# A change to a kernel

A Trainium2 kernel in raw Bass. Each change is traced through the code before it is run; then its result is given, and at the end why.

## The inputs

From the reference program:

~~~python
D_MODEL = 1024
BATCH = 1
SEQ = 256
DEPTH = 1
MEM_LEN = 256
ROPE_THETA = 500000.0
EPS = 1e-6
NEG = -1e30
Q_BLOCK = 128
N_BRANCH = 3
BRANCH_WIDTH = 512
A_HEADS = 8
A_HEAD_DIM = 64
A_ROT = A_HEAD_DIM // 4
IDX_HEADS = 8
IDX_DIM = 64
IDX_ROT = IDX_DIM // 4
TOPK_MAX = 256
B_HEADS = 8
B_NOPE = 64
B_ROPE = 32
B_VDIM = 64
B_QK = B_NOPE + B_ROPE
B_Q_RANK = 384
B_KV_RANK = 256
M_HEADS = 4
M_HEAD_DIM = 128
SPLITS = (
    A_HEADS * A_HEAD_DIM,
    A_HEADS * A_HEAD_DIM,
    A_HEADS * A_HEAD_DIM,
    IDX_HEADS * IDX_DIM,
    IDX_DIM,
    IDX_HEADS,
    BRANCH_WIDTH,
    B_Q_RANK,
    B_KV_RANK,
    B_ROPE,
    BRANCH_WIDTH,
    M_HEADS * M_HEAD_DIM,
    BRANCH_WIDTH,
    N_BRANCH * D_MODEL,
)
D_IN = (4 * A_HEADS * A_HEAD_DIM + IDX_DIM + IDX_HEADS + BRANCH_WIDTH
        + B_Q_RANK + B_KV_RANK + B_ROPE + BRANCH_WIDTH
        + M_HEADS * M_HEAD_DIM + BRANCH_WIDTH + N_BRANCH * D_MODEL)
CHUNK = 64
DA_HEADS = 4
DA_QK_DIM = D_MODEL // 16
def setup_inputs(seed=0):
    out = dict(first_inputs(seed))
    for name, value in second_inputs(seed + 1).items():
        if name != "x":
            out[name + "_2"] = value
    return out
def setup_inputs(seed=0):
    import zlib
    import numpy as np
    out = dict(_drawn_inputs(seed))
    spreads = {}
    factors = {'g_qn_a': 4.446,
     'g_kn_a': 7.616,
     'g_cq': 5.809,
     'g_ckv': 5.054,
     'g_qn_b': 5.232,
     'g_kn_b': 5.168,
     'g_mem': 8.0,
     'g_qn_m': 6.777,
     'g_kn_m': 7.871,
     'da_out_norm_2': 2.77,
     'norm_cross_2': 8.0,
     'norm_mem_2': 4.029,
     'cross_q_norm_2': 8.0,
     'cross_k_norm_2': 5.317,
     'b_group_2': 28.64,
     'b_expert_2': 29.377,
     'gla_out_norm_2': 4.15,
     'norm_ffn_2': 8.0}
    for name, (base, spread) in spreads.items():
        noise = np.random.default_rng([zlib.crc32(name.encode()), seed]).standard_normal(out[name].shape)
        drawn = base * np.exp(spread * noise) if base else spread * noise
        out[name] = __import__('jax').numpy.asarray(drawn.astype(out[name].dtype))
    for name, factor in factors.items():
        out[name] = (out[name] * factor).astype(out[name].dtype)
    return out
~~~

## The kernel

This version passes the check below. Parts that the changes do not touch are left out, as marked.

~~~python
import math
from contextlib import ExitStack
import numpy as np
import concourse.bass as bass
from concourse import mybir
F32 = mybir.dt.float32
I32 = mybir.dt.int32
BF16 = mybir.dt.bfloat16
U32 = mybir.dt.uint32
ALU = mybir.AluOpType
ACT = mybir.ActivationFunctionType
AX_X = mybir.AxisListType.X
P = 128
D = 1024
S = 256
TT = S // P
KD = D // P
EPS = 1e-6
NEG = -1e30
TAKEN = -3e38
# ... lines 21 to 23 left out
N_EXPERTS = 32
# ... lines 25 to 27 left out
GROUP = 4
CAP = 128 // GROUP
GROUPS = N_EXPERTS // GROUP
LAM_INIT = 0.8 - 0.6 * math.exp(0.0)
RSQRT_SEED = float(0x5F3759DF)
SLOT = KD * 512
RING = 4
# ... lines 35 to 41 stand in the diff
    with ctx:
        def sb(name, cols, dt=F32, parts=P):
            return ctx.enter_context(nc.sbuf_tensor(name, [parts, cols], dt))
        def sem(name):
            return ctx.enter_context(nc.semaphore(name))
# ... lines 47 to 49 left out
        ZT = BIG1[:, 0:3072]
        PT = BIG1[:, 3072:4096]
        X = BIG1[:, 4096:6144]
# ... lines 53 to 56 left out
        XT = BIG2[:, 3328:5376]
        R1 = sb("R1", TT * D)
        R2 = sb("R2", KD * S)
        R4 = sb("R4", 1536)
        R5 = sb("R5", 4096)
        SQE = sb("SQE", SLOT)
        ident = sb("ident", P)
# ... lines 64 to 74 stand in the diff
        GB = sb("GB", GB_N)
        pos_i = sb("pos_i", TT, I32)
        trig = PJ[:, 7936:8128]
        iota_i = trig[:, 0:64].bitcast(I32)
# ... lines 79 to 85 stand in the diff
        GR = EX[0:GC_N, 512:640]
        ROT = PT[:, 0:512]
# ... lines 88 to 90 left out
        RS = sb("RS", 32)
        SMALL = sb("SMALL", 80)
        FLAG = sb("FLAG", 1, I32)
        slots = [ring[:, i * SLOT:(i + 1) * SLOT] for i in range(RING)] + [PJ[:, 0:SLOT], PJ[:, SLOT:2 * SLOT]]
        def v2(t, n=D):
            return t[:, 0:TT * n].rearrange("p (t n) -> p t n", t=TT)
        def kt(ap, k):
            return ap.rearrange("p (k s) -> p k s", k=k)
        X3, R1v, R3v = v2(X), v2(R1), v2(R3)
        ZTv = v2(ZT)
        XT3, R2T = kt(XT[:, :], KD), kt(R2[:, :], KD)
# ... lines 102 to 109 left out
        KT4 = kt(R5[:, 2048:3072], 4)
        KIT = R5[:, 2048:2304]
# ... lines 112 to 118 stand in the diff
        KEN = PJ[:, 6656:7680].rearrange("p (c n d) -> p c n d", c=2, n=4)
        ATT = R5[:, 3072:4096].rearrange("p (t h q) -> p t h q", t=TT, h=4)
# ... lines 121 to 134 left out
        def rt(c, *dims):
            n = int(np.prod(dims))
            ap = RT[:, c:c + n]
# ... lines 138 to 149 stand in the diff
        M_pick, M_gpick = (R3[:, 768 + i * 256:1024 + i * 256].rearrange("p (t n) -> p t n", t=TT) for i in range(2))
        spare = [R5[:, :], SQE[:, :], BIG2[:, 1280:5376], BIG1[:, 2048:6144]]
        OUT = v2(R1)
        ACC = [ctx.enter_context(nc.psum_tensor(f"ACC{i}", [P, 1024], F32)) for i in range(2)]
        AUX = [ctx.enter_context(nc.psum_tensor(f"AUX{i}", [P, 512], F32)) for i in range(4)]
# ... lines 155 to 161 left out
        consts_ready = sem("consts_ready")
# ... lines 163 to 169 left out
        rows_squared = sem("rows_squared")
        mem_scaled = sem("mem_scaled")
        rows_normed = sem("rows_normed")
# ... lines 173 to 187 left out
        decay_a = sem("decay_a")
        decay_e = sem("decay_e")
# ... lines 190 to 204 stand in the diff
        moe_input = sem("moe_input")
        moe_gate = sem("moe_gate")
# ... lines 207 to 228 left out
        router_landed = sem("router_landed")
# ... lines 230 to 281 left out
        def slot_of(name):
            c = chunk_at[name]
            width = chunks[c][1]
            k = SLOT // width
            return slots[c % RING][:, 0:k * width].rearrange("p (k n) -> p k n", k=k)
        acc_no, aux_no, aux_uses, last_job = {}, {}, [0] * 4, {}
        def wait_full(eng, key):
            if key in acc_no:
                n = acc_no[key]
                eng.wait_ge(acc_full[n % 2], n // 2 + 1)
                return ACC[n % 2]
            b, n = aux_no[key]
            eng.wait_ge(aux_full[b], n + 1)
            return AUX[b]
        def wait_drained(eng, key):
            if key in acc_no:
                n = acc_no[key]
                eng.wait_ge(acc_free[n % 2], n // 2 + 1)
            else:
                b, n = aux_no[key]
                eng.wait_ge(aux_free[b], n + 1)
        def free_sem(key):
            return acc_free[acc_no[key] % 2] if key in acc_no else aux_free[aux_no[key][0]]
# ... lines 305 to 312 left out
        first_unit, n_units = {}, 0
# ... lines 314 to 322 left out
        jobs = {}
        for t in range(TT):
# ... lines 325 to 334 left out
            jobs["km", t] = [R1v[:, t, 128 * j:128 * j + 128] for j in range(4)]
            jobs["dq", t] = [DQ[:, t, 128 * j:128 * j + 128] for j in range(4)]
# ... lines 337 to 343 stand in the diff
        for t in range(TT):
            jobs["mix", t, 0] = [MIXA[:, t, 128 * j:128 * j + 128] for j in range(4)]
            jobs["mix", t, 1] = [MIXG[:, t, 128 * j:128 * j + 128] for j in range(4)]
# ... lines 347 to 358 stand in the diff
                  (GF[:, :], A["norm_ffn_2"][0].rearrange("(p k) -> p k", k=KD))]
# ... lines 360 to 368 left out
        def _(pe):
            def acc(key):
                n = len(acc_no)
                acc_no[key] = n
                if n >= 2:
                    pe.wait_ge(acc_free[n % 2], n // 2)
                return ACC[n % 2], acc_full[n % 2]
            def aux(b, key):
                n = aux_uses[b]
                aux_uses[b] += 1
                aux_no[key] = (b, n)
                if n:
                    pe.wait_ge(aux_free[b], n)
                return AUX[b], aux_full[b]
            def wait_chunk(name):
                c = chunk_at[name]
                pe.wait_ge(slot_landed[c % RING], landed_value[c])
            def project(name, lhs, k=KD, a=0, width=512, key=None, between=None):
                wait_chunk(name)
                bank, full = acc(key or name)
# ... lines 389 to 427 left out
            def turn(b, key):
                bank, full = aux(b, key)
                for j, src in enumerate(jobs[key]):
                    mm = nc.tensor.transpose(bank[0:src.shape[1], j * P:(j + 1) * P], src, ident[:, :])
                mm.then_inc(full, 1)
            def turn_rows(name, n, tiles=range(TT), spread=2):
                for t in tiles:
                    pe.wait_ge(rows_normed, 2 * n + t + 1)
                    for g in range(2):
                        turn(spread * t + g, (name, t, g))
            def wait_turned(name, tiles=range(TT)):
                for t in tiles:
                    for g in range(2):
                        wait_drained(pe, (name, t, g))
# ... lines 442 to 662 left out
            for t in range(TT):
                bank, full = aux(3, ("gla", t))
                for h in range(4):
# ... lines 666 to 668 left out
                    for c in range(2):
                        if 2 * t + c:
                            mm = nc.tensor.matmul(bank[64 * c:64 * c + 64, h * P:(h + 1) * P],
                                                  QLZ[:, h, t * P + 64 * c:t * P + 64 * c + 64],
                                                  ST[:, 2 * t + c - 1, h // 2, :], start=False, stop=(c == 1),
                                                  skip_group_check=True)
# ... lines 675 to 710 left out
            for t in range(TT):
                for g in range(2):
                    turn(2 * t + g, ("xk", t, g))
# ... lines 714 to 770 stand in the diff
                return stream[n % STREAM]
# ... lines 772 to 792 stand in the diff
                mm.then_inc(moe_turned, 1)
# ... lines 794 to 798 left out
                w = [kt(wait_weights(g, 2, e), 4) for e in range(GROUP)]
# ... lines 800 to 806 left out
                for h in range(2):
                    pe.wait_ge(moe_out[h], g + 1)
                    for t in range(TT):
                        nc.tensor.matmul(ACC[t][:, h * 512:(h + 1) * 512], M_place[:, t * P:(t + 1) * P],
                                         M_o[:, h * 512:(h + 1) * 512], start=False, stop=False, skip_group_check=True)
# ... lines 812 to 823 stand in the diff
                with pe.Fori(0, N_EXPERTS) as e:
                    for s in range(3):
                        pe.wait_ge(all_landed[s], e * 16 + 16)
                    for t in range(TT):
# ... lines 828 to 839 left out
                        for k in range(4):
                            for h in range(2):
                                mm = nc.tensor.matmul(ACC[t][:, h * 512:(h + 1) * 512], M_hidt[:, k, :],
                                                      all_down[:, k, h * 512:(h + 1) * 512], start=False, stop=False,
                                                      skip_group_check=True)
                        mm.then_inc(all_added, 1)
            for t in range(TT):
                for h in range(2):
                    mm = nc.tensor.matmul(ACC[t][:, h * 512:(h + 1) * 512], zeros[:, 0:64].bitcast(BF16),
                                          causal[:, :].bitcast(BF16), start=False, stop=True, skip_group_check=True)
            mm.then_inc(y_done, 1)
        @block.sync
        def _(sp):
            sp.dma_start(R1v, rows(A["mem"])).then_inc(mem_landed, 16)
            for dst, src in gains:
                sp.dma_start(dst, src).then_inc(gains_landed, 16)
            for c, (name, width, parts) in enumerate(chunks):
                if c >= RING:
                    wait_full(sp, last_job[chunks[c - RING][0]])
                for first, src in parts:
                    k, n = src.shape[1], src.shape[2]
                    dst = slot_of(name)[:, 0:k, first:first + n]
                    sp.dma_start(dst, src).then_inc(slot_landed[c % RING], 16)
                if c == 0:
                    sp.dma_start(X3, rows(A["x"])).then_inc(x_landed, 16)
                if c == RING - 1:
                    for dst, src in small:
                        sp.dma_start(dst, src, allow_slow_non_contiguous=dst.dtype == I32).then_inc(small_landed, 16)
                if name == "wout0":
                    wait_full(sp, ("merged", 1, 1))
                    wait_full(sp, ("merged", 1, 0))
# ... lines 871 to 878 stand in the diff
                        n = load_no(g, kind, e)
                        if n in (2, 3):
                            wait_full(sp, last_job[f"wcq{n - 2}"])
                        elif n == 4:
# ... lines 883 to 891 stand in the diff
                        sp.dma_start(stream[n % STREAM], w[g * GROUP + e].rearrange("(p k) n -> p (k n)", p=P)).then_inc(
                            moe_landed[n % STREAM], 16)
            sp.wait_ge(flag_ready, 1)
            fullest = sp.value_load(FLAG[0:1, 0:1])
            with sp.If(fullest > CAP):
                sp.wait_ge(moe_down, GROUPS)
                for w, dst, landed in ((WG, all_gates[0], 0), (WU, all_gates[1], 1), (WD, all_down, 2)):
                    sp.dma_start(dst, w[0].rearrange("(p k) n -> p k n", p=P)).then_inc(all_landed[landed], 16)
# ... lines 900 to 911 left out
        def _(pool):
            steps = [0]
            def link(ins):
                steps[0] += 1
                ins.then_inc(pool_steps, 1)
                pool.wait_ge(pool_steps, steps[0])
# ... lines 918 to 920 left out
            g.memset(past[:, :], 1.0)
# ... lines 922 to 927 stand in the diff
            link(g.iota(iota_i[:, :], pattern=[[1, 64]], base=0, channel_multiplier=0))
            g.tensor_copy(iota[:, :], iota_i[:, :])
            g.affine_select(out=ident[:, :], in_=ident[:, :], compare_op=ALU.not_equal, fill=1.0, base=0,
# ... lines 931 to 935 left out
            g.affine_select(out=future[:, :], in_=future[:, :], compare_op=ALU.is_gt, fill=0.0, base=0,
                            pattern=[[-1, P]], channel_multiplier=1)
# ... lines 938 to 946 stand in the diff
                tab = [trig[:, c + 16 * t:c + 16 * t + 16].rearrange("p (d s) -> p d s", s=step)[:, :, 0]
                       .unsqueeze(1).unsqueeze(1).broadcast_to([P, groups, 2, half]) for c in (160, 128)]
# ... lines 949 to 986 left out
            g.memset(causal[0:64, 192:256], NEG).then_inc(pads_cleared, 1)
# ... lines 988 to 991 left out
            pool.wait_ge(decay_e, 1)
# ... lines 993 to 998 stand in the diff
            steps = [0]
            def link(ins):
                steps[0] += 1
                ins.then_inc(act_steps, 1)
                act.wait_ge(act_steps, steps[0])
            def square_rows(n, src, junk, ready, tiles=range(TT)):
                for r in ready:
                    wait_drained(act, r) if r in acc_no else act.wait_ge(*r)
                for t in tiles:
                    last = a_.activation(junk[:, t, :], src[:, t, :], ACT.Square, scale=D ** -0.5,
                                         accum_out=SMALL[:, 64 + t:65 + t])
                last.then_inc(rows_squared, 1)
# ... lines 1011 to 1023 left out
            def drain_turned(key, dst, n, rows_=P):
                t = key[1]
                drain(key, [(dst[0:rows_, :, t * P:(t + 1) * P],
                             lambda b: b[0:rows_, 0:n * P].rearrange("p (k q) -> p k q", k=n))])
# ... lines 1028 to 1199 left out
            for t in range(TT):
# ... lines 1201 to 1205 left out
                if t:
                    for k in range(TT):
                        for h in range(2):
                            drain_turned(("xk", k, h), CK8[:, 4 * h:4 * h + 4, :], 4)
# ... lines 1210 to 1217 stand in the diff
                act.wait_ge(moe_gate, g + 1)
                a_.activation(M_gated, AUX[2][:, :], ACT.Tanh, scale=0.5).then_inc(moe_tanh, 1)
                act.wait_ge(moe_picks_turned, g + 1)
                a_.activation(M_place, AUX[3][:, 0:256], ACT.Copy).then_inc(moe_picks_t, 1)
                act.wait_ge(moe_down, g + 1)
                for h in range(2):
                    a_.activation(M_o[:, h * 512:(h + 1) * 512], AUX[2 + h][:, :], ACT.Copy).then_inc(moe_out[h], 1)
            act.wait_ge(flag_ready, 1)
            fullest = act.value_load(FLAG[0:1, 0:1])
            with act.If(fullest > CAP):
                with act.Fori(0, N_EXPERTS * TT) as u:
                    act.wait_ge(all_gate, u + 1)
                    a_.activation(M_gated, AUX[0][:, :], ACT.Tanh, scale=0.5).then_inc(all_tanh, 1)
            act.wait_ge(y_done, 1)
            a_.activation(OUT[:, 1, :], ACC[1][:, :], ACT.Copy).then_inc(out_ready2, 1)
        @block.vector
        def _(dve):
            v = nc.vector
            steps = [0]
            def link(ins):
# ... lines 1238 to 1244 stand in the diff
                seed = v.tensor_scalar(y.bitcast(I32), NWI[:, 0:n], -1.0, RSQRT_SEED, ALU.mult, ALU.add)
                if n > 1:
                    link(seed)
                if n == 1:
                    link(v.tensor_scalar(a, x, -0.5, None, ALU.mult))
                for k in range(3):
                    if n == 1:
                        link(v.scalar_tensor_tensor(out=b, in0=y, scalar=y, in1=a, op0=ALU.mult, op1=ALU.mult))
# ... lines 1253 to 1260 stand in the diff
                for t in range(TT):
                    v.tensor_scalar(dst[:, t, :], src[:, t, :], RS[:, t:t + 1], None, ALU.mult).then_inc(rows_normed, 1)
            def norm_tile(t, src, dst, squared):
                dve.wait_ge(rows_squared, squared)
                rsqrt(1, SMALL[:, 64 + t:65 + t])
                v.tensor_scalar(dst[:, t, :], src[:, t, :], RS[:, 0:1], None, ALU.mult).then_inc(rows_normed, 1)
            def drain_rows(name, dst, gain, tiles=range(TT), table=GC):
                for t in tiles:
                    for h in range(2):
                        key = (name, t, h)
                        bank = wait_full(dve, key)
                        v.tensor_tensor(dst[:, 4 * h:4 * h + 4, t * P:(t + 1) * P],
                                        bank[:, :].rearrange("p (k q) -> p k q", k=4),
                                        table[:, gain + 4 * h:gain + 4 * h + 4].unsqueeze(2).broadcast_to([P, 4, P]),
                                        ALU.mult).then_inc(free_sem(key), 1)
# ... lines 1276 to 1293 left out
            def hv(ap, h):
                return ap.rearrange("p (h w) -> p h w", h=h)
# ... lines 1296 to 1309 left out
                ins.then_inc(free_sem(("S", u)), 1)
# ... lines 1311 to 1326 left out
                free = free_sem(("O", u))
# ... lines 1328 to 1582 left out
            def apply_cross(T, gain, drained=None):
                def go():
                    if drained:
                        wait_drained(dve, drained)
                    for h in range(T.shape[1] // 256):
                        head = T[:, 256 * h:256 * h + 256]
# ... lines 1589 to 1593 left out
            def add_tile(key, t):
                bank = wait_full(dve, (key, t))
                v.tensor_tensor(X3[:, t, :], bank[:, :], X3[:, t, :], ALU.add).then_inc(free_sem((key, t)), 1)
                wait_drained(dve, (key, t))
            for t in range(TT):
                add_tile("wo", t)
                norm_tile(t, X3, ZTv, 6 + t)
                drain_rows("x2", XT3, GC_CROSS, [t])
            for t in range(TT):
                for h in range(2):
# ... lines 1604 to 1677 stand in the diff
                picks(M_gpick, 0, g)
# ... lines 1679 to 1741 left out
~~~

## The check

Each version is built for the chip and then run in the instruction-level simulator with its race detector on. The run must end, and the outputs must be finite and agree with the reference within bounds. A version can fail by a data race, a semaphore race, a deadlock, NaN or inf, wrong values, a read of memory that it has not written, or a refusal by the build. The simulator fills memory that was never written with NaN and refuses most reads of bytes that still belong to an earlier tile. The race detector takes semaphore waits and drains, with what follows from them, as order. Queue order serves between TensorE's matmuls and transposes, except in the row-tile case below; on another engine it does not order a compute instruction's write after an earlier compute instruction's read, whatever the distance. It also counts as data races, when nothing orders them, two engines on one PSUM bank and 32-partition quadrant, reads included; two matmuls from different row tiles of one tiling mode into one bank and quadrant; and two Pool instructions in which different Q7 cores both read or both write the same 16 partitions, the cores being counted from each operand's start partition. A wait on an engine's compute instruction covers its earlier compute instructions. Most reads of SBUF or PSUM bytes last written under another tensor's name are refused, padding included.

## Change 1, to the kernel above

~~~diff
--- before.py
+++ after.py
@@ -35,7 +35,7 @@
 STREAM = 10
 IN_QA, IN_KI, IN_ZA, IN_CQ, IN_CKV, IN_ZB, IN_QM, IN_ZM, IN_GATES = 0, 2048, 2120, 2632, 3016, 3304, 3816, 4328, 4840
 PJ_QA, PJ_KA, PJ_VA, PJ_QI, PJ_KI, PJ_WI, PJ_CKV, PJ_KR, PJ_CQ, PJ_QM, PJ_W = 0, 512, 1024, 1536, 2048, 2112, 2120, 2376, 2408, 2792, 3304
-GC_NORM, GC_MEM, GC_MIX, GC_CROSS, GC_MEM2, GC_CQ, GC_CKV, GC_GATEB, GC_N = 0, 8, 16, 24, 32, 40, 43, 45, 47
+GC_NORM, GC_MEM, GC_MIX, GC_CROSS, GC_MEM2, GC_CQ, GC_CKV, GC_GATEB, GC_FFN, GC_N = 0, 8, 16, 24, 32, 40, 43, 45, 47, 55
 GB_A, GB_B, GB_M, GB_DA, GB_DAO, GB_GLAO, GB_X, GB_ROUTE, GB_LAM, GB_N = 0, 128, 320, 576, 704, 832, 960, 1472, 1508, 1764
 def two_block_layer(nc, A, out):
     ctx = ExitStack()
@@ -64,11 +64,11 @@
         causal = sb("causal", S)
         past = sb("past", P)
         future = sb("future", P)
-        before = sb("before", P)
+        before = sb("before", P, BF16)
+        ones_h = sb("ones_h", P, BF16)
         ones = sb("ones", P)
         zeros = sb("zeros", P)
         iota = sb("iota", 64)
-        pref = sb("pref", 16)
         freq = sb("freq", 16)
         GC = sb("GC", GC_N)
         GF = sb("GF", KD)
@@ -79,7 +79,7 @@
         GW = PJ[0:16, 7680:7936]
         GRT = R4[0:16, 0:S]
         WR = R4[:, 0:KD * 36]
-        RT = R4[:, 512:1056]
+        RT = R4[:, 512:1184]
         SQ = SQE[:, 0:2048]
         SME = SQE[:, 2048:4096]
         SM, EX = SME[:, 0:1024], SME[:, 1024:2048]
@@ -112,7 +112,6 @@
         QBT, KBT = kt(R5[:, 0:2048], 8), kt(R5[:, 2048:4096], 8)
         QMT, KMT = kt(R5[:, 0:1024], 4), kt(R5[:, 1024:2048], 4)
         IX3, SEL3 = v2(IX, S), v2(SEL, S)
-        R_sel = RT[:, 0:64].rearrange("p (t n) -> p t n", t=TT)
         DQ, DK, DV, GV, GG = (PJ[:, i * 1024:(i + 1) * 1024].rearrange("p (t n) -> p t n", t=TT) for i in range(5))
         KNZ, KPZ, QLZ = (kt(ZT[:, i * 1024:(i + 1) * 1024], 4) for i in range(3))
         QP, QN, KE = (kt(PJ[:, 5120 + i * 512:5632 + i * 512], 2) for i in range(3))
@@ -138,12 +137,14 @@
             if len(dims) == 2:
                 return ap.rearrange("p (t n) -> p t n", t=dims[0])
             return ap.rearrange("p (t g j) -> p t g j", t=dims[0], g=dims[1]) if len(dims) == 3 else ap
-        R_log, R_m, R_m1, R_m2 = rt(64, TT, 36), rt(136, TT), rt(138, TT), rt(140, TT)
-        R_w4, R_gs, R_w8, R_el = rt(144, TT, 4), rt(152, TT, 4), rt(160, TT, 8), rt(176, TT, 8)
-        R_s1, R_s2, R_big = rt(192, TT, 8), rt(208, TT, 8), rt(224, TT, 4, 8)
-        R_dif, R_dif4, R_dif2 = RT[:, 288:298], rt(288, TT, 4), rt(296, TT)
-        R_exp, R_exp4, R_exp2 = RT[:, 300:310], rt(300, TT, 4), rt(308, TT)
-        R_gate, R_rank, R_over = rt(320, TT, 34), rt(400, TT, 34), rt(480, TT, 32)
+        R_log, R_left, R_open = rt(0, TT, 40), rt(80, TT, 8), rt(96, TT, 4)
+        R_top, R_first, R_two = rt(104, TT, 8), rt(120, TT, 8), rt(136, TT, 8)
+        R_le, R_rest, R_rank = rt(152, TT, 32), rt(216, TT, 32), rt(280, TT, 32)
+        R_dif, R_exp = rt(344, TT, 37), rt(418, TT, 37)
+        R_den, R_full = rt(492, TT), rt(494, 1)
+        R_gate, R_over = rt(496, TT, 32), rt(560, TT, 32)
+        SELH = rt(624, TT, 16).bitcast(BF16)
+        R_rs = SMALL[:, 76:78]
         M_xt = kt(R1[:, 0:1024], KD)
         M_o, M_gated, M_hid = R2[:, 0:1024], R2[:, 1024:1536], R2[:, 1536:2048]
         M_hidt, M_place = kt(R3[:, 0:512], 4), R3[:, 512:768]
@@ -190,15 +191,19 @@
         gla_products = sem("gla_products")
         gla_padded = sem("gla_padded")
         mix_ready = sem("mix_ready")
-        route_work = sem("route_work")
+        router_scaled = sem("router_scaled")
         route_exp = sem("route_exp")
+        rows_out = sem("rows_out")
+        x3_squared = sem("x3_squared")
+        x3_scale = sem("x3_scale")
+        rows_scaled = sem("rows_scaled")
+        x3_summed = sem("x3_summed")
         route_ready = sem("route_ready")
-        rank_ready = sem("rank_ready")
         flag_ready = sem("flag_ready")
         dve_steps = sem("dve_steps")
         act_steps = sem("act_steps")
         pool_steps = sem("pool_steps")
-        x_in_sum = sem("x_in_sum")
+        x3_done = sem("x3_done")
         moe_landed = [sem(f"moe_landed{i}") for i in range(STREAM)]
         moe_picks = sem("moe_picks")
         moe_gathered = sem("moe_gathered")
@@ -337,7 +342,7 @@
             jobs["dk", t] = [DK[:, t, 128 * j:128 * j + 128] for j in range(4)]
             for g in range(2):
                 for name, view in (("mem", R1v), ("x0", ZTv), ("merged", R1v), ("mem2", R3v), ("x1", ZTv),
-                                   ("x2", ZTv), ("x3", ZTv), ("xq", v2(R2)), ("xk", R1v)):
+                                   ("x2", ZTv), ("x3", X3), ("all", ZTv), ("xq", v2(R2)), ("xk", R1v)):
                     jobs[name, t, g] = [view[:, t, 512 * g + 128 * j:512 * g + 128 * j + 128] for j in range(4)]
         MIXA = R4[:, 0:1024].rearrange("p (t n) -> p t n", t=TT)
         MIXG = GG
@@ -347,12 +352,12 @@
         gains = [(GR[r:r + n, :], A[name][0].rearrange("(k p) -> k p", p=P)) for name, r, n in (
             ("g_norm", GC_NORM, 8), ("g_mem", GC_MEM, 8), ("norm_mix_2", GC_MIX, 8), ("norm_cross_2", GC_CROSS, 8),
             ("norm_mem_2", GC_MEM2, 8), ("g_cq", GC_CQ, 3), ("g_ckv", GC_CKV, 2),
-            ("gla_gate_b_2", GC_GATEB, 2))]
+            ("gla_gate_b_2", GC_GATEB, 2), ("norm_ffn_2", GC_FFN, 8))]
         small = [(GB[:, c:c + n], A[name][0:1, :].broadcast_to([P, n])) for name, c, n in (
             ("g_qn_a", GB_A, 64), ("g_kn_a", GB_A + 64, 64), ("g_qn_b", GB_B, 96), ("g_kn_b", GB_B + 96, 96),
             ("g_qn_m", GB_M, 128), ("g_kn_m", GB_M + 128, 128), ("da_q_norm_2", GB_DA, 64), ("da_k_norm_2", GB_DA + 64, 64),
             ("da_out_norm_2", GB_DAO, 128), ("gla_out_norm_2", GB_GLAO, 128), ("cross_q_norm_2", GB_X, 256),
-            ("cross_k_norm_2", GB_X + 256, 256), ("b_group_2", GB_ROUTE, 4), ("b_expert_2", GB_ROUTE + 4, 32),
+            ("cross_k_norm_2", GB_X + 256, 256), ("b_expert_2", GB_ROUTE, 32), ("b_group_2", GB_ROUTE + 32, 4),
             ("lambda_q1_2", GB_LAM, 64), ("lambda_k1_2", GB_LAM + 64, 64), ("lambda_q2_2", GB_LAM + 128, 64),
             ("lambda_k2_2", GB_LAM + 192, 64))]
         small += [(pos_i[:, :], A["positions"][0].rearrange("(t p) -> p t", p=P)), (GW[:, :], A["gla_gate_w_2"][0]),
@@ -714,57 +719,84 @@
             turn_queries(1)
             wait_turned("xq")
             wait_turned("xk")
-            attend("C", 0, 4)
-            for t in range(TT):
-                bank, full = acc(("wco", t))
-                for head in range(4):
-                    if t == 0:
-                        if head < 3:
-                            attend("C", 4 + head, 5 + head)
-                        wait_drained(pe, ("O", first_unit["C"] + head))
-                    elif head == 2:
-                        turn_rows("x3", 4, [0])
-                    for h in range(2):
-                        wait_chunk(f"wco{h}")
-                        for i in (2 * head, 2 * head + 1):
-                            mm = nc.tensor.matmul(bank[:, h * 512:(h + 1) * 512], XT3[:, i, t * P:(t + 1) * P],
-                                                  slot_of(f"wco{h}")[:, i, :], start=(i == 0), stop=(i == KD - 1),
-                                                  skip_group_check=True)
+            def start_sum(t):
+                for h in range(2):
+                    wait_drained(pe, ("wcq", t, h))
+                for h in range(2):
+                    nc.tensor.matmul(ACC[t][:, h * 512:(h + 1) * 512], ident[:, :], X3[:, t, h * 512:(h + 1) * 512],
+                                     start=True, stop=False, skip_group_check=True)
+            WR3 = WR[:, :].rearrange("p (k n) -> p k n", k=KD)
+            def add_wco(t, h, ks):
+                wait_chunk(f"wco{h}")
+                for i in ks:
+                    mm = nc.tensor.matmul(ACC[t][:, h * 512:(h + 1) * 512], XT3[:, i, t * P:(t + 1) * P],
+                                          slot_of(f"wco{h}")[:, i, :], start=False, stop=False, skip_group_check=True)
+                return mm
+            def turn_x3(b, t, h):
+                pe.wait_ge(rows_out, 2 * t + h + 1)
+                turn(b, ("x3", t, h))
+            def score_experts(t):
+                bank, full = aux(3, ("router", t))
+                for i in range(KD):
+                    if i % 4 == 0:
+                        wait_drained(pe, ("x3", t, i // 4))
+                    mm = nc.tensor.matmul(bank[:, 0:36], R2T[:, i, t * P:(t + 1) * P], WR3[:, i, :],
+                                          start=(i == 0), stop=(i == KD - 1))
                 mm.then_inc(full, 1)
-            for h in range(2):
-                last_job[f"wco{h}"] = ("wco", 1)
-            pe.wait_ge(router_landed, 32)
-            bank, full = aux(2, "router")
-            WR3 = WR[:, :].rearrange("p (k n) -> p k n", k=KD)
-            def start_sum(t):
-                wait_drained(pe, ("wco", t))
-                for h in range(2):
-                    mm = nc.tensor.matmul(ACC[t][:, h * 512:(h + 1) * 512], ident[:, :], X3[:, t, h * 512:(h + 1) * 512],
-                                          start=True, stop=False, skip_group_check=True)
-                return mm
-            for t in range(TT):
+            def count_before(t):
+                pe.wait_ge(route_ready, t + 1)
+                bank, full = aux(3, ("ranks", t))
+                mm = nc.tensor.matmul(bank[:, 0:32], before[:, :], SELH[:, t, :], start=True, stop=(t == 0))
                 if t:
-                    start_sum(0)
-                    turn_rows("x3", 4, [1], spread=0)
-                wait_turned("x3", [t])
-                for i in range(KD):
-                    mm = nc.tensor.matmul(bank[:, 36 * t:36 * t + 36], XT3[:, i, t * P:(t + 1) * P], WR3[:, i, :],
-                                          start=(i == 0), stop=(i == KD - 1))
-            mm.then_inc(full, 1)
-            start_sum(1).then_inc(x_in_sum, 1)
-            pe.wait_ge(route_ready, 1)
-            bank, full = aux(1, "ranks")
-            nc.tensor.matmul(bank[:, 0:32], before[:, :], R_sel[:, 0, :], start=True, stop=True)
-            nc.tensor.matmul(bank[:, 32:64], before[:, :], R_sel[:, 1, :], start=True, stop=False)
-            nc.tensor.matmul(bank[:, 32:64], ones[:, :], R_sel[:, 0, :], start=False, stop=True)
-            nc.tensor.matmul(bank[:, 64:96], ones[:, :], R_sel[:, 0, :], start=True, stop=False)
-            nc.tensor.matmul(bank[:, 64:96], ones[:, :], R_sel[:, 1, :], start=False, stop=True).then_inc(full, 1)
-            def gather():
+                    mm = nc.tensor.matmul(bank[:, 0:32], ones_h[:, :], SELH[:, 0, :], start=False, stop=True)
+                mm.then_inc(full, 1)
+            def gather(t):
+                for k in range(KD):
+                    mm = nc.tensor.matmul(AUX[k // 4][:, (k % 4) * P:(k % 4 + 1) * P], ZTv[:, t, k * P:(k + 1) * P],
+                                          M_pick[:, t, :], start=(t == 0), stop=(t == TT - 1), skip_group_check=True)
+                    if t and k % 4 == 3:
+                        mm.then_inc(moe_gathered, 1)
+            def gather_next(g):
                 for k in range(KD):
                     for t in range(TT):
                         mm = nc.tensor.matmul(AUX[k // 4][:, (k % 4) * P:(k % 4 + 1) * P], ZTv[:, t, k * P:(k + 1) * P],
                                               M_pick[:, t, :], start=(t == 0), stop=(t == TT - 1))
-                mm.then_inc(moe_gathered, 1)
+                    if k % 4 == 3:
+                        mm.then_inc(moe_gathered, 1)
+            start_sum(0)
+            attend("C", 0, 2)
+            start_sum(1)
+            attend("C", 2, 4)
+            for head in range(4):
+                if head < 3:
+                    attend("C", 4 + head, 5 + head)
+                wait_drained(pe, ("O", first_unit["C"] + head))
+                for h in range(2):
+                    mm = add_wco(0, h, (2 * head, 2 * head + 1))
+            mm.then_inc(x3_done, 1)
+            add_wco(1, 0, range(0, 4))
+            turn_x3(0, 0, 0)
+            turn_x3(1, 0, 1)
+            add_wco(1, 0, range(4, KD)).then_inc(x3_done, 1)
+            pe.wait_ge(router_scaled, 1)
+            score_experts(0)
+            add_wco(1, 1, range(0, 4))
+            turn_x3(2, 1, 0)
+            add_wco(1, 1, range(4, KD)).then_inc(x3_done, 1)
+            count_before(0)
+            turn_x3(2, 1, 1)
+            score_experts(1)
+            pe.wait_ge(moe_picks, 1)
+            pe.wait_ge(rows_scaled, 1)
+            gather(0)
+            count_before(1)
+            pe.wait_ge(rows_scaled, 2)
+            pe.wait_ge(moe_picks, 2)
+            gather(1)
+            wait_drained(pe, ("ranks", 1))
+            bank, full = aux(3, "totals")
+            nc.tensor.matmul(bank[:, 0:32], ones_h[:, :], SELH[:, 0, :], start=True, stop=False)
+            nc.tensor.matmul(bank[:, 0:32], ones_h[:, :], SELH[:, 1, :], start=False, stop=True).then_inc(full, 1)
             def wait_weights(g, kind, e):
                 n = load_no(g, kind, e)
                 pe.wait_ge(moe_landed[n % STREAM], 16 * (n // STREAM + 1))
@@ -772,21 +804,20 @@
             def expert_rows(bank, g, kind, done):
                 w = [kt(wait_weights(g, kind, e), KD) for e in range(GROUP)]
                 for k in range(KD):
+                    if k % 4 == 0:
+                        pe.wait_ge(moe_input, 2 * g + k // 4 + 1)
                     for e in range(GROUP):
                         r = slice(CAP * e, CAP * e + CAP)
                         mm = nc.tensor.matmul(bank[r, :], M_xt[:, k, r], w[e][:, k, :], start=(k == 0), stop=(k == KD - 1))
                 mm.then_inc(done, 1)
-            pe.wait_ge(moe_picks, 1)
-            wait_drained(pe, "router")
-            wait_drained(pe, "ranks")
-            gather()
             for g in range(GROUPS):
-                pe.wait_ge(moe_input, g + 1)
                 expert_rows(AUX[2], g, 0, moe_gate)
+                if g == 0:
+                    wait_drained(pe, "totals")
                 expert_rows(AUX[3], g, 1, moe_up)
                 if g + 1 < GROUPS:
-                    pe.wait_ge(moe_picks, g + 2)
-                    gather()
+                    pe.wait_ge(moe_picks, g + 3)
+                    gather_next(g + 1)
                 pe.wait_ge(moe_hidden, g + 1)
                 for j in range(4):
                     mm = nc.tensor.transpose(AUX[2][:, j * P:(j + 1) * P], M_hid[:, j * P:(j + 1) * P], ident[:, :])
@@ -812,12 +843,12 @@
             pe.wait_ge(flag_ready, 1)
             fullest = pe.value_load(FLAG[0:1, 0:1])
             with pe.If(fullest > CAP):
-                pe.wait_ge(moe_input, GROUPS)
+                pe.wait_ge(moe_input, 2 * GROUPS)
                 for h in range(2):
                     pe.wait_ge(moe_out[h], GROUPS)
                 for t in range(TT):
                     for g in range(2):
-                        for j, src in enumerate(jobs["x3", t, g]):
+                        for j, src in enumerate(jobs["all", t, g]):
                             mm = nc.tensor.transpose(AUX[2 * t + g][:, j * P:(j + 1) * P], src, ident[:, :])
                 mm.then_inc(all_rows_turned, 1)
                 pe.wait_ge(all_input, 1)
@@ -871,8 +902,8 @@
                     sp.dma_start(R1v, rows(A["mem_2"])).then_inc(mem2_landed, 16)
             wait_full(sp, ("mix", 1, 1))
             wait_full(sp, ("mix", 1, 0))
-            for name, a, b in (("w_group_2", 0, 4), ("w_expert_2", 4, 36)):
-                sp.dma_start(kt(WR, KD)[:, :, a:b], A[name][0].rearrange("(p k) n -> p k n", k=KD)).then_inc(router_landed, 16)
+            for name, a, b in (("w_group_2", 32, 36), ("w_expert_2", 0, 32)):
+                sp.dma_start(kt(WR, KD)[:, :, a:b], A[name][0].rearrange("(k p) n -> p k n", p=P)).then_inc(router_landed, 16)
             for g in range(GROUPS):
                 for kind, w in enumerate((WG, WU, WD)):
                     for e in range(GROUP):
@@ -883,9 +914,10 @@
                             wait_full(sp, ("S", first_unit["C"] + 3))
                             wait_full(sp, ("T", first_unit["C"] + 3))
                         elif n in (6, 7):
-                            wait_full(sp, last_job[f"wco{n - 6}"])
-                        elif n == 8:
-                            sp.wait_ge(x_in_sum, 1)
+                            sp.wait_ge(x3_done, n - 4)
+                        elif n == 9:
+                            wait_full(sp, ("x3", 1, 1))
+                            sp.wait_ge(rows_scaled, 2)
                         elif n >= STREAM:
                             before_g, before_kind = (n - STREAM) // GROUP // 3, (n - STREAM) // GROUP % 3
                             sp.wait_ge((moe_gate, moe_up, moe_down)[before_kind], before_g + 1)
@@ -922,6 +954,7 @@
             g.memset(future[:, :], 1.0)
             g.memset(before[:, :], 1.0)
             g.memset(ones[:, :], 1.0)
+            g.memset(ones_h[:, :], 1.0)
             g.memset(zeros[:, :], 0.0)
             for j in range(16):
                 g.memset(freq[:, j:j + 1], float(np.float32(THETA) ** np.float32(-j / 16)))
@@ -938,9 +971,8 @@
             link(g.affine_select(out=before[:, :], in_=before[:, :], compare_op=ALU.is_gt, fill=0.0, base=0,
                                  pattern=[[1, P]], channel_multiplier=-1))
             link(g.memset(past[0:64, 64:128], 0.0))
-            link(g.memset(future[64:128, 0:64], 0.0))
-            g.tensor_scalar(pref[:, 0:8], iota[:, 0:8], -1.0, 8.0, ALU.mult, ALU.add)
-            g.tensor_scalar(pref[:, 8:12], iota[:, 0:4], -1.0, 4.0, ALU.mult, ALU.add).then_inc(consts_ready, 1)
+            g.memset(future[64:128, 0:64], 0.0).then_inc(consts_ready, 1)
+            pool.wait_ge(consts_ready, 1)
             g.memset(QPAD, 0.0).then_inc(pads_cleared, 1)
             def rope(view, t, off, half, step, groups):
                 x = view[:, :, off:off + 2 * half].rearrange("p g (a d) -> p g a d", a=2)
@@ -993,6 +1025,14 @@
             g.tensor_tensor(QP, kt(GQ, 2), kt(EP, 2), ALU.mult)
             g.tensor_tensor(QN, kt(GQ, 2), kt(EN, 2), ALU.mult)
             g.tensor_tensor(KE, kt(GK, 2), kt(EE, 2), ALU.mult).then_inc(gla_products, 1)
+            for t in range(TT):
+                wait_full(pool, ("mix", t, 0))
+            g.memset(R_log[:, :, 36:40], NEG)
+            g.memset(R_first, -TAKEN)
+            g.memset(R_two, -TAKEN)
+            pool.wait_ge(router_landed, 32)
+            g.tensor_tensor(kt(WR, KD), kt(WR, KD), GC[:, GC_FFN:GC_FFN + KD].unsqueeze(2).broadcast_to([P, KD, 36]),
+                            ALU.mult).then_inc(router_scaled, 1)
         @block.scalar
         def _(act):
             a_ = nc.scalar
@@ -1210,8 +1250,24 @@
                 for h in range(2):
                     drain_turned(("xq", t, h), CQ8[:, 4 * h:4 * h + 4, :], 4)
             soften("C")
-            for t in range(TT):
-                square_rows(5, X3, ZTv, [("wco", t)], [t])
+            def square_x3(t, h):
+                act.wait_ge(rows_out, 2 * t + h + 1)
+                a_.activation(SQ[:, (2 * t + h) * 512:(2 * t + h + 1) * 512], X3[:, t, h * 512:(h + 1) * 512], ACT.Square,
+                              scale=D ** -0.5, accum_out=SMALL[:, 64 + 2 * t + h:65 + 2 * t + h]).then_inc(x3_squared, 1)
+            def scale_rows(t):
+                act.wait_ge(x3_scale, t + 1)
+                a_.activation(ZTv[:, t, :].rearrange("q (k p) -> q k p", k=KD), X3[:, t, :].rearrange("q (p k) -> q k p", k=KD),
+                              ACT.Copy, scale=R_rs[:, t:t + 1]).then_inc(rows_scaled, 1)
+            square_x3(0, 0)
+            square_x3(0, 1)
+            for h in range(2):
+                drain_turned(("x3", 0, h), R2T[:, 4 * h:4 * h + 4, :], 4)
+            square_x3(1, 0)
+            scale_rows(0)
+            drain_turned(("x3", 1, 0), R2T[:, 0:4, :], 4)
+            square_x3(1, 1)
+            drain_turned(("x3", 1, 1), R2T[:, 4:8, :], 4)
+            scale_rows(1)
             act.wait_ge(route_exp, 1)
             a_.activation(R_exp, R_dif, ACT.Exp).then_inc(route_exp, 1)
             for g in range(GROUPS):
@@ -1238,7 +1294,7 @@
                 steps[0] += 1
                 ins.then_inc(dve_steps, 1)
                 dve.wait_ge(dve_steps, steps[0])
-            def rsqrt(n, src):
+            def rsqrt(n, src, out=None):
                 x, y, a, b = (NW[:, i * 32:i * 32 + n] for i in range(4))
                 link(v.tensor_scalar(x, src, EPS, None, ALU.add))
                 link(v.tensor_scalar(NWI[:, 0:n], x.bitcast(I32), 1, None, ALU.logical_shift_right))
@@ -1253,8 +1309,11 @@
                     else:
                         link(v.tensor_tensor(a, y, y, ALU.mult))
                         link(v.scalar_tensor_tensor(out=b, in0=a, scalar=-0.5, in1=x, op0=ALU.mult, op1=ALU.mult))
-                    dst = RS[:, 0:n] if k == 2 else y
-                    link(v.scalar_tensor_tensor(out=dst, in0=b, scalar=1.5, in1=y, op0=ALU.add, op1=ALU.mult))
+                    dst = y if k < 2 else RS[:, 0:n] if out is None else out
+                    ins = v.scalar_tensor_tensor(out=dst, in0=b, scalar=1.5, in1=y, op0=ALU.add, op1=ALU.mult)
+                    if k == 2 and out is not None:
+                        return ins
+                    link(ins)
             def norm_rows(n, src, dst, squared):
                 dve.wait_ge(rows_squared, squared)
                 rsqrt(2, SMALL[:, 64:66])
@@ -1604,74 +1663,80 @@
                     c = slice(t * D + h * 512, t * D + h * 512 + 512)
                     norm_heads(SQ[:, c], 2, 256, apply_cross(R2[:, c], GB_X, ("wcq", t, h)), 1)
             attention("C")
-            for t in range(TT):
-                add_tile("wco", t)
-                dve.wait_ge(rows_squared, 8 + t)
-                rsqrt(1, SMALL[:, 64 + t:65 + t])
-                v.tensor_scalar(ZTv[:, t, :].rearrange("q (k p) -> q k p", k=KD),
-                                X3[:, t, :].rearrange("q (p k) -> q k p", k=KD), RS[:, 0:1], None,
-                                ALU.mult).then_inc(rows_normed, 1)
-                drain_rows("x3", XT3, 0, [t], GF)
-            b4 = lambda ap, n: ap.unsqueeze(2).broadcast_to([P, TT, n])
-            bank = wait_full(dve, "router")
-            v.tensor_tensor(R_log, bank[:, 0:72].rearrange("p (t n) -> p t n", t=TT),
-                            GB[:, GB_ROUTE:GB_ROUTE + 36].unsqueeze(1).broadcast_to([P, TT, 36]),
-                            ALU.add).then_inc(free_sem("router"), 1)
-            wait_drained(dve, "router")
-            lg, le = R_log[:, :, 0:4], R_log[:, :, 4:36].rearrange("p t (g j) -> p t g j", g=4)
-            def first_best(x, n, m, w, one, pr):
-                link(v.tensor_reduce(m, x, AX_X, ALU.max))
-                link(v.tensor_tensor(w, x, b4(m, n), ALU.is_equal))
-                link(v.tensor_tensor(w, w, pr.unsqueeze(1).broadcast_to([P, TT, n]), ALU.mult))
-                link(v.tensor_reduce(R_m, w, AX_X, ALU.max))
-                link(v.tensor_tensor(one, w, b4(R_m, n), ALU.is_equal))
-            first_best(lg, 4, R_m1, R_w4, R_gs, pref[:, 8:12])
-            link(v.tensor_tensor(R_dif4, lg, b4(R_m1, 4), ALU.subtract))
-            link(v.tensor_tensor(R_big, le, R_gs.unsqueeze(3).broadcast_to([P, TT, 4, 8]), ALU.mult))
-            link(v.tensor_reduce(R_el, R_big.rearrange("p t g j -> p t j g"), AX_X, ALU.add))
-            first_best(R_el, 8, R_m1, R_w8, R_s1, pref[:, 0:8])
-            link(v.scalar_tensor_tensor(out=R_el, in0=R_s1, scalar=NEG, in1=R_el, op0=ALU.mult, op1=ALU.add))
-            first_best(R_el, 8, R_m2, R_w8, R_s2, pref[:, 0:8])
-            v.tensor_tensor(R_dif2, R_m2, R_m1, ALU.subtract).then_inc(route_exp, 1)
-            dve.wait_ge(route_exp, 2)
-            link(v.tensor_reduce(R_m1, R_exp4, AX_X, ALU.add))
-            link(v.scalar_tensor_tensor(out=R_m2, in0=R_exp2, scalar=1.0, in1=R_m1, op0=ALU.add, op1=ALU.mult))
-            link(v.reciprocal(R_m1, R_m2))
-            link(v.tensor_tensor(R_m2, R_m1, R_exp2, ALU.mult))
-            link(v.tensor_tensor(R_w8, R_s1, b4(R_m1, 8), ALU.mult))
-            link(v.tensor_tensor(R_el, R_s2, b4(R_m2, 8), ALU.mult))
-            link(v.tensor_tensor(R_w8, R_w8, R_el, ALU.add))
-            link(v.tensor_tensor(R_s1, R_s1, R_s2, ALU.add))
-            for t in range(TT):
-                for dst, src in ((R_gate[:, t, 0:32], R_w8), (R_sel[:, t, :], R_s1)):
-                    ins = v.tensor_tensor(hv(dst, 4), R_gs[:, t, :].unsqueeze(2).broadcast_to([P, 4, 8]),
-                                          src[:, t, :].unsqueeze(1).broadcast_to([P, 4, 8]), ALU.mult)
-            ins.then_inc(route_ready, 1)
-            bank = wait_full(dve, "ranks")
-            link(v.tensor_reduce(R_m[:, 0:1], bank[:, 64:96], AX_X, ALU.max))
-            v.tensor_copy(FLAG[:, :], R_m[:, 0:1]).then_inc(flag_ready, 1)
-            rk = R_rank[:, :, 0:32]
-            link(v.scalar_tensor_tensor(out=rk, in0=bank[:, 0:64].rearrange("p (t n) -> p t n", t=TT), scalar=1.0,
-                                        in1=R_sel, op0=ALU.add, op1=ALU.mult))
-            link(v.tensor_scalar(rk, rk, -1.0, None, ALU.add))
-            link(v.tensor_scalar(R_over, rk, CAP - 0.5, 0.5, ALU.is_gt, ALU.mult))
-            v.tensor_tensor(R_over, R_over, R_gate[:, :, 0:32], ALU.mult).then_inc(free_sem("ranks"), 1)
-            wait_drained(dve, "ranks")
-            pl = iota[:, 0:CAP].unsqueeze(1).broadcast_to([P, GROUP, CAP])
+            def take_x3(t, h):
+                dve.wait_ge(x3_done, 1 + t + (t and h))
+                v.tensor_copy(X3[:, t, h * 512:(h + 1) * 512], ACC[t][:, h * 512:(h + 1) * 512]).then_inc(rows_out, 1)
+            def scale_of(t):
+                dve.wait_ge(x3_squared, 2 * t + 2)
+                dve.wait_ge(rows_out, 2 * t + 2)
+                c = 64 + 2 * t
+                v.tensor_tensor(SMALL[:, c:c + 1], SMALL[:, c:c + 1], SMALL[:, c + 1:c + 2], ALU.add).then_inc(x3_summed, 1)
+                dve.wait_ge(x3_summed, t + 1)
+                rsqrt(1, SMALL[:, c:c + 1], R_rs[:, t:t + 1]).then_inc(x3_scale, 1)
+                dve.wait_ge(x3_scale, t + 1)
+            def route(t):
+                bank = wait_full(dve, ("router", t))
+                v.scalar_tensor_tensor(out=R_log[:, t, 0:36], in0=bank[:, 0:36], scalar=R_rs[:, t:t + 1],
+                                       in1=GB[:, GB_ROUTE:GB_ROUTE + 36], op0=ALU.mult,
+                                       op1=ALU.add).then_inc(free_sem(("router", t)), 1)
+                wait_drained(dve, ("router", t))
+                link(v.tensor_reduce(R_first[:, t, 0:1], R_log[:, t, 32:36], AX_X, ALU.max))
+                link(v.match_replace(R_left[:, t, :], R_first[:, t, :], R_log[:, t, 32:40], TAKEN))
+                link(v.tensor_scalar(R_open[:, t, :], R_left[:, t, 0:4], -2e38, NEG, ALU.is_gt, ALU.mult))
+                link(v.tensor_tensor(hv(R_le[:, t, :], 4), hv(R_log[:, t, 0:32], 4),
+                                     R_open[:, t, :].unsqueeze(2).broadcast_to([P, 4, 8]), ALU.add))
+                link(v.max(R_top[:, t, :], R_le[:, t, :]))
+                link(v.tensor_copy(R_two[:, t, 0:2], R_top[:, t, 0:2]))
+                link(v.match_replace(R_rest[:, t, :], R_two[:, t, :], R_le[:, t, :], TAKEN))
+                v.tensor_scalar(SELH[:, t, :], R_rest[:, t, :], -2e38, None, ALU.is_lt).then_inc(route_ready, 1)
+            def rank(t):
+                dve.wait_ge(route_ready, t + 1)
+                bank = wait_full(dve, ("ranks", t))
+                v.scalar_tensor_tensor(out=R_rank[:, t, :], in0=bank[:, 0:32], scalar=1.0, in1=SELH[:, t, :], op0=ALU.add,
+                                       op1=ALU.mult).then_inc(free_sem(("ranks", t)), 1)
+                wait_drained(dve, ("ranks", t))
+            pl = iota[:, 1:CAP + 1].unsqueeze(1).broadcast_to([P, GROUP, CAP])
             permuted = M_hid.rearrange("q (k p) -> q p k", k=4)
             def picks(dst, t, g):
                 return v.tensor_tensor(dst[:, t, :].rearrange("p (e c) -> p e c", e=GROUP), pl,
                                        R_rank[:, t, GROUP * g:GROUP * g + GROUP].unsqueeze(2).broadcast_to([P, GROUP, CAP]),
                                        ALU.is_equal)
             def take_input(g):
-                dve.wait_ge(moe_gathered, g + 1)
-                for h in range(2):
-                    ins = v.tensor_tensor(M_xt[:, 4 * h:4 * h + 4, :], AUX[h][:, :].rearrange("p (k c) -> p k c", k=4),
-                                          GF[:, 4 * h:4 * h + 4].unsqueeze(2).broadcast_to([P, 4, P]), ALU.mult)
-                ins.then_inc(moe_input, 1)
-            picks(M_pick, 0, 0)
+                for h in range(2):
+                    dve.wait_ge(moe_gathered, 2 * g + h + 1)
+                    v.tensor_tensor(M_xt[:, 4 * h:4 * h + 4, :], AUX[h][:, :].rearrange("p (k c) -> p k c", k=4),
+                                    GF[:, 4 * h:4 * h + 4].unsqueeze(2).broadcast_to([P, 4, P]),
+                                    ALU.mult).then_inc(moe_input, 1)
+            take_x3(0, 0)
+            take_x3(0, 1)
+            scale_of(0)
+            route(0)
+            take_x3(1, 0)
+            rank(0)
+            picks(M_pick, 0, 0).then_inc(moe_picks, 1)
+            take_x3(1, 1)
+            scale_of(1)
+            route(1)
+            rank(1)
             picks(M_pick, 1, 0).then_inc(moe_picks, 1)
+            v.tensor_tensor(R_dif[:, :, 0:32], R_le, R_top[:, :, 0:1].broadcast_to([P, TT, 32]), ALU.subtract)
+            v.tensor_tensor(R_dif[:, :, 32:36], R_log[:, :, 32:36], R_first[:, :, 0:1].broadcast_to([P, TT, 4]), ALU.subtract)
+            v.tensor_tensor(R_dif[:, :, 36:37], R_top[:, :, 1:2], R_top[:, :, 0:1], ALU.subtract).then_inc(route_exp, 1)
             take_input(0)
+            dve.wait_ge(route_exp, 2)
+            link(v.tensor_reduce(R_den, R_exp[:, :, 32:36], AX_X, ALU.add))
+            link(v.scalar_tensor_tensor(out=R_den, in0=R_exp[:, :, 36], scalar=1.0, in1=R_den, op0=ALU.add, op1=ALU.mult))
+            link(v.reciprocal(R_den, R_den))
+            for t in range(TT):
+                ins = v.scalar_tensor_tensor(out=R_gate[:, t, :], in0=R_exp[:, t, 0:32], scalar=R_den[:, t:t + 1],
+                                             in1=SELH[:, t, :], op0=ALU.mult, op1=ALU.mult)
+            link(ins)
+            bank = wait_full(dve, "totals")
+            link(v.tensor_reduce(R_full, bank[:, 0:32], AX_X, ALU.max))
+            v.tensor_copy(FLAG[:, :], R_full).then_inc(flag_ready, 1)
+            link(v.tensor_scalar(R_over, R_rank, CAP + 0.5, 0.5, ALU.is_gt, ALU.mult))
+            v.tensor_tensor(R_over, R_over, R_gate, ALU.mult).then_inc(free_sem("totals"), 1)
+            wait_drained(dve, "totals")
             for g in range(GROUPS):
                 if g:
                     dve.wait_ge(moe_picks_turned, g)
~~~

### Trace

1. The hunks, in order.
 - Constants: GC grows to 55 columns, with GC_FFN at 47.
 - Buffers: `before` becomes BF16, `ones_h` is new, `pref` goes.
 - RT widens to `R4[:, 512:1184]` and its views are laid out again. SELH is bf16 in RT, and `R_rs` is `SMALL[:, 76:78]`.
 - Semaphores: `router_scaled`, `rows_out`, `x3_squared`, `x3_scale`, `rows_scaled`, `x3_summed` and `x3_done` come. `route_work`, `rank_ready` and `x_in_sum` go.
 - Jobs: "x3" now transposes X3, and "all" transposes ZTv.
 - TensorE: the cross output accumulates into ACC[t] on top of X. Routing runs per tile in AUX[3]. `gather` is split by tile into AUX[0] and AUX[1].
 - SP: router weights use `(k p)` order, and the waits for loads 6, 7, 8 and 9 change.
 - Pool: `ones_h` memset, R_log, R_first and R_two memsets, and WR scaled by GC.
 - ScalarE: `square_x3` with junk output in SQ, drains into R2T, and `scale_rows` into ZTv.
 - VectorE: rsqrt with `out`, then take, scale, route, rank, picks and gates.

2. RT layout. R_log takes 0–79, R_left 80–95, R_open 96–103, R_top 104–119, R_first 120–135, R_two 136–151, R_le 152–215, R_rest 216–279 and R_rank 280–343. R_dif takes 344–417, R_exp 418–491, R_den 492–493, R_full 494, R_gate 496–559, R_over 560–623 and SELH 624–655. RT has 672 columns, so nothing overlaps or runs out. SELH per tile is 16 fp32 words, or 32 bf16.

3. Is RT written early, over MIXA in `R4[:, 0:1024]`? Pool first does `wait_full(pool, ("mix", t, 0))` for both tiles, which follows the transposes that read MIXA. WR (288 columns) is loaded after the mix waits on SP, and Pool waits `router_landed` 32. Closed.

4. The routing operands. `match_replace` takes eight values and an eight-element `R_log[:, t, 32:40]`. Columns 36–39 hold NEG from Pool, and R_first[1:8] holds 3e38, which matches nothing. `v.max` gives eight from 32. VectorE reads Pool's constants after the "router" bank, which follows `pe.wait_ge(router_scaled, 1)`. The score is X·(gain·W), scaled by R_rs, plus the bias in expert-then-group order, as `b_expert_2`, `b_group_2` and the WR columns now stand. Closed.

5. The ACC banks. `start_sum(t)` waits for ("wcq", t, h) to be drained, and each half of ACC[t] is a bank of its own (512 fp32). One `start=True` opens each, and `add_wco` adds with `start=False`. x3_done becomes 1 after both halves of tile 0, 2 after half 0 of tile 1, and 3 after half 1. `take_x3` waits 1, 1, 2, 3. The (1,0) copy reads the first bank of ACC[1] while TensorE writes the second. Different banks, so no conflict.

6. AUX reuse. x3 of tile 0 uses AUX[0] and AUX[1], both drained before `score_experts(0)` ends and so before `gather(0)`. Tile 1 uses AUX[2] twice, and `aux` waits for the first drain. Router, ranks and totals take turns on AUX[3] through `aux`. `expert_rows(AUX[3], ...)` follows `wait_drained(pe, "totals")`. Closed.

7. The gather, traced by hand. `gather(0)` runs k=0 into `AUX[0][:, 0:128]` with start=True, then k=1 into columns 128:256 with start=True, then k=2 and k=3 the same way. Does each start stay within its columns? The PSUM page of the Trainium skill says that a first matmul clears the written bits of the whole 2 KiB bank over the quadrants it writes, not only its own columns. AUX[0] is 512 fp32, exactly one bank, and the output covers all 128 partitions. After k=3 only columns 384:512 have bits set.

8. `gather(1)` then runs k=0 with start=False on columns 0:128, where the bits are clear. It overwrites tile 0's rows instead of adding. The same holds for k=1 and k=2, and for k=4, 5 and 6 in AUX[1]. `skip_group_check=True` silences the group check. `gather_next` finishes both tiles of one k before the next, so later groups are sound. For group 0, tokens of tile 0 lose six of eight feature chunks: wrong values, finite, unless something stops the run sooner.

9. The SP loads. The four whole-slot spare buffers are `spare = [R5[:, :], SQE[:, :], BIG2[:, 1280:5376], BIG1[:, 2048:6144]]`. The list `stream` itself is left out. `slots` has six entries and `spare` four, which together make STREAM = 10. The waits show the order: 2 and 3 wait for wcq, 6 and 7 for wco, 4 for the last cross S and T, and the old 8 for X in the sum. That leaves R5 and SQE for 4 and 5, and BIG2 and BIG1 for 8 and 9.

10. Are 8 and 9 safe? BIG2 holds XT3, last read by `add_wco(1, 1, ...)`, and load 7 waits x3_done 3 before load 8. BIG1 holds X, last read by the turn ("x3", 1, 1) and by `scale_rows(1)`, and both are waited for at 9. Safe.

11. Is SQE safe? `square_x3` writes `SQ[:, (2 * t + h) * 512:...]`, and SQ is `SQE[:, 0:2048]`. The removed call squared into ZTv, so no ScalarE write to SQE came here before. Load 5 has no branch of its own. Its last waits are S and T of cross unit 3, at load 4. T full comes before that unit's O and before x3_done 1.

12. Does anything order load 5 against the squares? ScalarE waits `rows_out`, which comes from `take_x3`, which comes from x3_done. TensorE waits on `moe_landed` only in `wait_weights`, after all of this. SP waits on nothing from ScalarE's squares until load 9. So neither side waits for the other: the DMA of expert weights into SQE and the squares into SQE are unordered writes of the same bytes.

13. Does the unseen order of `stream` rescue this? SQE would have to be load 9. Then BIG1 would come at 8 or earlier, after at most x3_done 3, while `take_x3(1, 1)` still writes X and ScalarE still reads it. No placement orders both buffers.

14. Remaining places. `moe_picks` reaches 2 for group 0, so `g + 3` fits one more per group. `moe_gathered` and `moe_input` count two per group, as `2 * g + h + 1` and `2 * GROUPS` expect. R_rs at SMALL 76:78 is clear of the partial sums at 64:68. No cycle of waits appears.

15. Weighing. Two faults stand: the gather's cleared bits give wrong values, seen only when outputs are compared, and the squares into SQE collide with the weight load without any order. The detector meets the second during the run and on every schedule, so the forecast is a data race on SQE between ScalarE's `square_x3` and the streamed expert weights.

Verdict before the run: it fails with a data race (chance of passing: 4 in 100).

### Result

The version failed with a data race.

~~~text
RaceCondition: Single-core race (core 0)
WRITE(SQE) without proper synchronization with prior op WRITE(SQE) that updates moe_landed5 to 16, but this WRITE only waited on moe_landed5 >= 0. The prior op is SDMA packets on HWDGE queue of SP (qSPDynamicHW) engines 0,1,2,3,4,5,6,7,8,9,10,11,12,13,14,15 (#83 on engine 0).
Prior Instruction I-3243 :  SP DMACopy out=[dt.float32@SQE_set:[[4096, 128], [1, 4096]]] in=[dt.float32@in_w_e_up_2_dram_set+524288:[[4096, 128], [1, 4096]]] queue=qSPDynamicHW mode=Copy oob_is_err=True cce_op=AluOpType.bypass single_packet=False ant_dge_precooked=True  update:S[moe_landed5]+=16
Current Instruction I-4083 : ACT Activation wait:S[rows_out]>=1 out=[dt.float32@SQE_set:[[4096, 128], [1, 512]], dt.float32@SMALL_set+64:[[80, 128], [1, 1]]] in=[dt.float32@BIG1_set+4096:[[6144, 128], [1, 512]], 0, 0.03125, 0] func=ActivationFunctionType.Square  update:S[x3_squared]++1
~~~

## Trying a fix

Steps 11 and 12 found it: I-3243 fills SQE for moe_landed5, and I-4083, behind only rows_out>=1, squares into it. A repair needs a destination outside every streamed slot; ZTv offers one without delaying load 5. Steps 7 and 8 also need one start per bank.

~~~diff
--- before.py
+++ after.py
@@ -754,5 +754,5 @@
                 for k in range(KD):
                     mm = nc.tensor.matmul(AUX[k // 4][:, (k % 4) * P:(k % 4 + 1) * P], ZTv[:, t, k * P:(k + 1) * P],
-                                          M_pick[:, t, :], start=(t == 0), stop=(t == TT - 1), skip_group_check=True)
+                                          M_pick[:, t, :], start=(t == 0 and k % 4 == 0), stop=(t == TT - 1), skip_group_check=True)
                     if t and k % 4 == 3:
                         mm.then_inc(moe_gathered, 1)
@@ -1253,5 +1253,5 @@
             def square_x3(t, h):
                 act.wait_ge(rows_out, 2 * t + h + 1)
-                a_.activation(SQ[:, (2 * t + h) * 512:(2 * t + h + 1) * 512], X3[:, t, h * 512:(h + 1) * 512], ACT.Square,
+                a_.activation(ZTv[:, t, h * 512:(h + 1) * 512], X3[:, t, h * 512:(h + 1) * 512], ACT.Square,
                               scale=D ** -0.5, accum_out=SMALL[:, 64 + 2 * t + h:65 + 2 * t + h]).then_inc(x3_squared, 1)
             def scale_rows(t):
~~~

ZTv ends at BIG1 column 2048, where the spare slot begins. `scale_rows(t)` overwrites the squares only after `x3_scale`, which follows both `x3_squared` counts. In each gather bank, the first matmul clears all written bits; the other columns then overwrite, and tile 1 adds. The remaining risk lies in left-out uses of ZT or R4 and in a fault hidden behind the race; the printed waits make a pass likely. Chance of passing: 84 in 100.

The patched version passed the check.

The run confirms that the two edits together pass, though not on a chip; no run tested the `gather` edit alone. Moving the squares back to ZTv cures the race without a new wait, and takes back only the change's move of them into SQ. The paragraph before the patch says a repair "needs a destination outside every streamed slot", which is too strong: a wait of SP for `x3_squared` 4 before load 5 would order the writes too, at the cost of holding that load.

## Why change 1 failed

Two writes of the same bytes, one by a DMA and one by an engine, need an order by waits or drains between them; the rule is the check's, and the message applies it. In the starting kernel `square_rows(5, X3, ZTv, ...)` put the squares into ZTv, so SQE was free for the weights.

A chip could be harmed (not run): by the code, squares landing after the load replace up to half of an expert's up weights before `expert_rows` reads them.

The trace in hindsight. The forecast before the run was right; steps 11 and 12 decided it. Step 12 has a false clause: "SP waits on nothing from ScalarE's squares until load 9". Load 7 waits `x3_done` 3, which follows `score_experts(0)`, whose waits need the tile 0 drains that ScalarE issues after both tile 0 squares. The finding stands, as load 5 comes earlier.

Step 9 inferred the place of SQE from a left-out list; the message settles it as load 5. Step 14's later `moe_picks` counts rest on left-out lines.

The second fault, of steps 7 and 8, follows from the PSUM page of the Trainium skill, but no run showed it: the failing run stopped at the race. The patched version does not have it, since `start=(t == 0 and k % 4 == 0)` clears each bank once.

To carry over. When a change moves an output into a buffer that is also a streaming slot, find the slot's load and the waits around it, and check that they order that DMA against the new write, in either direction.
